# A change to a kernel

A Trainium2 kernel in Tile. Each change is traced through the code before it is run; then its result is given, and at the end why.

## The inputs

From the reference program:

~~~python
D_MODEL = 2048
BATCH = 1
SEQ = 256
DEPTH = 2
N_MIXERS = 2
N_CONF = (DEPTH + 1) // 2
N_MAMBA = DEPTH // 2
CONF_KERNEL = 31
D_FF = 4 * D_MODEL
MB_EXPAND = 2
D_INNER = MB_EXPAND * D_MODEL
MB_HEADDIM = 64
MB_HEADS = D_INNER // MB_HEADDIM
MB_GROUPS = 8
MB_HPG = MB_HEADS // MB_GROUPS
MB_STATE = 128
MB_CONV = 4
MB_CHUNK = 128
MB_CONV_CH = D_INNER + 2 * MB_GROUPS * MB_STATE
MB_IN_COLS = 2 * D_INNER + 2 * MB_GROUPS * MB_STATE + MB_HEADS
EPS = 1e-6
kernel_name = "hybrid_conformer_conv_mamba2_ssd_adaln"
_drawn_inputs = setup_inputs
def setup_inputs(seed: int = 0) -> dict:
    key = jax.random.key(seed)
    ks = jax.random.split(key, 32)
    f32 = jnp.float32
    def nrm(k, shape, scale):
        return jax.random.normal(k, shape, f32) * scale
    dt0 = jnp.exp(jax.random.uniform(ks[20], (N_MAMBA, MB_HEADS), f32, np.log(1e-3), np.log(1e-1)))
    dt_bias = dt0 + jnp.log(-jnp.expm1(-dt0))
    a_log = jnp.log(jax.random.uniform(ks[21], (N_MAMBA, MB_HEADS), f32, 1.0, 16.0))
    return {
        "x": nrm(ks[0], (BATCH, SEQ, D_MODEL), 1.0),
        "c": nrm(ks[1], (BATCH, D_MODEL), 1.0),
        "w_mod": nrm(ks[2], (DEPTH, D_MODEL, 6 * D_MODEL), 0.5 * D_MODEL ** -0.5),
        "b_mod": nrm(ks[3], (DEPTH, 6 * D_MODEL), 0.02),
        "norm_mix_g": 1.0 + nrm(ks[4], (DEPTH, D_MODEL), 0.02),
        "norm_mlp_g": 1.0 + nrm(ks[5], (DEPTH, D_MODEL), 0.02),
        "final_norm_g": 1.0 + nrm(ks[6], (D_MODEL,), 0.02),
        "cf_w_pw1": nrm(ks[7], (N_CONF, D_MODEL, 2 * D_MODEL), D_MODEL ** -0.5),
        "cf_b_pw1": nrm(ks[8], (N_CONF, 2 * D_MODEL), 0.02),
        "cf_w_dw": nrm(ks[9], (N_CONF, CONF_KERNEL, D_MODEL), CONF_KERNEL ** -0.5),
        "cf_b_dw": nrm(ks[10], (N_CONF, D_MODEL), 0.02),
        "cf_ln_g": 1.0 + nrm(ks[11], (N_CONF, D_MODEL), 0.02),
        "cf_ln_b": nrm(ks[12], (N_CONF, D_MODEL), 0.02),
        "cf_w_pw2": nrm(ks[13], (N_CONF, D_MODEL, D_MODEL), D_MODEL ** -0.5),
        "cf_b_pw2": nrm(ks[14], (N_CONF, D_MODEL), 0.02),
        "mb_w_in": nrm(ks[15], (N_MAMBA, D_MODEL, MB_IN_COLS), D_MODEL ** -0.5),
        "mb_conv_w": nrm(ks[16], (N_MAMBA, MB_CONV, MB_CONV_CH), MB_CONV ** -0.5),
        "mb_conv_b": nrm(ks[17], (N_MAMBA, MB_CONV_CH), 0.02),
        "mb_dt_bias": dt_bias,
        "mb_a_log": a_log,
        "mb_d": 1.0 + nrm(ks[18], (N_MAMBA, MB_HEADS), 0.02),
        "mb_norm_g": 1.0 + nrm(ks[19], (N_MAMBA, D_INNER), 0.02),
        "mb_w_out": nrm(ks[22], (N_MAMBA, D_INNER, D_MODEL), D_INNER ** -0.5),
        "mlp_w1": nrm(ks[23], (DEPTH, D_MODEL, D_FF), D_MODEL ** -0.5),
        "mlp_w2": nrm(ks[24], (DEPTH, D_FF, D_MODEL), D_FF ** -0.5),
    }
def setup_inputs(seed=0):
    import zlib
    import numpy as np
    out = dict(_drawn_inputs(seed))
    spreads = {}
    factors = {'norm_mix_g': 6.126,
     'norm_mlp_g': 4.384,
     'final_norm_g': 7.93,
     'cf_b_pw1': 8.0,
     'cf_b_dw': 6.936,
     'cf_ln_g': 8.0,
     'cf_ln_b': 8.0,
     'cf_b_pw2': 8.0,
     'mb_conv_b': 54.687,
     'mb_d': 64.0,
     'mb_norm_g': 64.0}
    for name, (base, spread) in spreads.items():
        noise = np.random.default_rng([zlib.crc32(name.encode()), seed]).standard_normal(out[name].shape)
        drawn = base * np.exp(spread * noise) if base else spread * noise
        out[name] = __import__('jax').numpy.asarray(drawn.astype(out[name].dtype))
    for name, factor in factors.items():
        out[name] = (out[name] * factor).astype(out[name].dtype)
    return out
~~~

## The kernel

This version passes the check below. Parts that the changes do not touch are left out, as marked.

~~~python
import numpy as np
from contextlib import ExitStack, nullcontext
import concourse.bass as bass
import concourse.tile as tile
from concourse import mybir
from concourse.masks import make_identity
F32 = mybir.dt.float32
F32R = mybir.dt.float32r
AF = mybir.ActivationFunctionType
ALU = mybir.AluOpType
PSUM = bass.MemoryType.PSUM
DRAM = bass.MemoryType.DRAM
P = 128
T = 256
D = 2048
NT = D // P
FF = 8192
TAPS = 31
HEADS = 64
GROUPS = 8
Q = 128
EPS = 1e-6
NEG = -1.0e30
SH1, SC1, G1, SH2, SC2, G2 = range(6)
def spread(n, slots):
    return [(i + 1) * n // slots - i * n // slots for i in range(slots)]
AHEAD, AHEAD_IN, AHEAD_OUT = 150, 200, 300
AHEAD_EMPTY = 60
AHEAD_GLU, AHEAD_CHAIN, AHEAD_NORM = 40, 400, 200
LATER = (G1, SC2, SH2, G2)
RATE_PW1 = [1] * 16 + [0] * 4
FILL, BETWEEN = 3, 5
RATE_PW2 = spread(9, 12) + [2, 1, 2, 1]
RATE_OPEN = [1] * 9 + [0] * 3
RATE_MLP = spread(80, 116) + [0] * 50
RATE_OUT = spread(24, 32)
RATE_LAST = spread(8, 12)
RATE_MLP = spread(80, 116) + [0] * 50
RATE_OUT = spread(24, 32)
FIRST = 3
OPEN = 3
ACT_TAPS = 28
TE_ROWS = (3, 4, 5, 13, 14, 15)
LONG = T + 7
EARLY = [(0, s, 4 * g + i) for s, g in ((G1, 0), (G1, 1), (G1, 2), (SC2, 0), (SH2, 0), (SH2, 1)) for i in range(4)]
for _i in range(8):
    EARLY += [(0, *((G1, 12 + 2 * _i) if _i < 2 else (SC2, 2 * _i))), (0, SH2, 8 + _i),
              (0, *((G1, 13 + 2 * _i) if _i < 2 else (SC2, 2 * _i + 1)))]
PE_GROUPS = {(0, SH2, g) for g in range(4)}
WAIT = 3
_FIELDS = [
    ("c", 16), ("b_mod", 192), ("norm_mix_g", 32), ("norm_mlp_g", 32), ("final_g", 16),
    ("b_pw1", 32), ("w_dw", 16 * TAPS), ("b_dw", 16), ("ln_g", 16), ("ln_b", 16), ("b_pw2", 16),
    ("conv_w", 48 * 4), ("conv_b", 48), ("d_skip", 32), ("norm_g", 32), ("dt_bias", 1), ("a_log", 1),
]
OFF = {}
_o = 0
for _n, _w in _FIELDS:
    OFF[_n] = _o
    _o += _w
NPAR = _o
def _cols(v):
    return np.asarray(v).reshape(-1, P).T
def _tiles(w, cols=512, kt=4):
    k, n = w.shape
    return np.ascontiguousarray(
        w.reshape(k // (kt * P), kt, P, n // cols, cols).transpose(3, 0, 2, 1, 4))
def layout(inp):
    a = {n: np.asarray(v) for n, v in inp.items()}
    f = np.float32
    head = np.zeros((P, 2), f)
    head[:HEADS, 0] = a["mb_dt_bias"].reshape(-1)
    head[:HEADS, 1] = a["mb_a_log"].reshape(-1)
    order = np.arange(D).reshape(NT, P)
    for ct in TE_ROWS:
        order[ct] = order[ct].reshape(32, 4).T.reshape(-1)
    order = order.reshape(-1)
    par = np.concatenate([
        _cols(a["c"]), _cols(a["b_mod"]), _cols(a["norm_mix_g"]), _cols(a["norm_mlp_g"]),
        _cols(a["final_norm_g"]), _cols(a["cf_b_pw1"]),
        a["cf_w_dw"][0].reshape(TAPS, NT, P).transpose(2, 1, 0).reshape(P, -1),
        *(_cols(np.asarray(a[n]).reshape(-1)[order]) for n in ("cf_b_dw", "cf_ln_g", "cf_ln_b")), _cols(a["cf_b_pw2"]),
        a["mb_conv_w"][0].reshape(4, 48, P).transpose(2, 1, 0).reshape(P, -1),
        _cols(a["mb_conv_b"]), _cols(np.repeat(a["mb_d"].reshape(-1), 64)), _cols(a["mb_norm_g"]),
        head], axis=1)
    pw1 = a["cf_w_pw1"][0].reshape(D, 2, 8, 256).transpose(0, 2, 1, 3).reshape(D, 2 * D)
    w_in = a["mb_w_in"][0]
    z = w_in[:, :4096].reshape(D, GROUPS, 512)
    x = w_in[:, 4096:8192].reshape(D, GROUPS, 512)
    b = w_in[:, 8192:9216].reshape(D, GROUPS, 128)
    cc = w_in[:, 9216:10240].reshape(D, GROUPS, 128)
    main = np.concatenate([b, cc, x, z], axis=2).reshape(D, GROUPS * 1280)
    wdt = np.zeros((D, P), f)
    wdt[:, :HEADS] = w_in[:, 10240:]
    w2 = a["mlp_w2"].reshape(2, 4, D, D)
    wm = a["w_mod"].reshape(2, D, 6, NT, P)
    wmt = np.ascontiguousarray(wm.transpose(0, 2, 3, 4, 1))
    for l, s, g in PE_GROUPS:
        cols = wm[l, :, s, 4 * g:4 * g + 4].reshape(4, 4, P, 512)
        wmt[l, s, 4 * g:4 * g + 4] = cols.transpose(0, 2, 1, 3).reshape(4, P, D)
    taps = np.zeros((32, D), f)
    taps[:TAPS] = a["cf_w_dw"][0].reshape(TAPS, D)
    quad = np.zeros((len(TE_ROWS), 4, 32, 8, 4, 32), f)
    for i, ct in enumerate(TE_ROWS):
        w = taps[:, ct * P:(ct + 1) * P].reshape(4, 8, 32, 4)
        for p in range(32):
            quad[i, :, p, :, :, p] = w[:, :, p, :]
    return {
        "quad": quad.reshape(len(TE_ROWS), P, 8, P),
        "fg": np.ascontiguousarray(a["final_norm_g"].reshape(1, D)),
        "xT": np.ascontiguousarray(a["x"][0].T.reshape(4, 4, P, T).transpose(0, 2, 1, 3)),
        "crow": np.ascontiguousarray(a["c"].reshape(1, D)),
        "par": np.ascontiguousarray(par.astype(f, copy=False)),
        "wmT": wmt,
        "pw1": _tiles(pw1), "pw2": _tiles(a["cf_w_pw2"][0][order]),
        "wdt": np.ascontiguousarray(wdt.reshape(NT, P, P).transpose(1, 0, 2)),
        "win": _tiles(main),
        "wout": np.stack([_tiles(a["mb_w_out"][0][i * D:(i + 1) * D]) for i in range(2)]),
        "w1": np.stack([_tiles(a["mlp_w1"][i]) for i in range(2)]),
        "w2": np.stack([np.stack([_tiles(w2[i, j]) for j in range(4)]) for i in range(2)]),
    }
OUT_SHAPE = (2, P, D)
def unlayout(o):
    return np.ascontiguousarray(o.reshape(1, T, D))
def lag(n):
    for _ in range(n):
        yield
class Trunk:
    def __init__(self, ctx, nc, tc, a):
        self.nc, self.tc, self.a = nc, tc, a
        pool = lambda n, **kw: ctx.enter_context(tc.tile_pool(name=n, **kw))
        self.one = pool("one", bufs=1)
        self.big = pool("big", bufs=1)
        self.wp = pool("wp", bufs=1)
        self.tp = pool("tp", bufs=2)
        self.mm = pool("mm", bufs=6, space=PSUM)
        self.ms = pool("ms", bufs=2, space=PSUM)
        self.dr = pool("dr", bufs=1, space=DRAM)
        self.uid = 0
        self.jobs = []
        self.todo = []
        self.ahead = AHEAD
        self.ring, self.rings = 0, ("wm", "hid", "hid")
        self.mod = {}
        self.rows_left = []
        self.act = None
        self.side = self.mm, "mm"
        self.prologue()
    def nm(self, s):
        self.uid += 1
        return f"{s}_{self.uid}"
    def t(self, tag, shape, dt=F32, bufs=None):
        kw = {} if bufs is None else {"bufs": bufs}
        return self.tp.tile(shape, dt, tag=tag, name=self.nm(tag), **kw)
    def b(self, tag, shape, dt=F32, bufs=4):
        return self.big.tile(shape, dt, tag=tag, name=self.nm(tag), bufs=bufs)
    def bank(self, pool, tag):
        return pool.tile([P, 512], F32, tag=tag, name=self.nm(tag))
    def col(self, field, i, n=1):
        o = OFF[field] + i
        return self.par[:, o:o + n]
    def const(self, name, shape):
        return self.one.tile(shape, F32, tag=name, name=name)
    def prologue(self):
        nc, a = self.nc, self.a
        self.h = [self.b("h", [P, 4, T]) for _ in range(4)]
        self.par = self.const("par", [P, NPAR])
        scb = self.const("scb", [P, D])
        self.scb = scb
        self.ones = self.const("ones", [P, P])
        nc.gpsimd.memset(self.ones, 1.0)
        row = self.b("wm", [1, D], bufs=2)
        nc.sync.dma_start(out=row, in_=a["crow"])
        nc.scalar.dma_start(out=self.par, in_=a["par"])
        for g in range(4):
            nc.sync.dma_start(out=self.h[g], in_=a["xT"][g])
        for i in range(4):
            ps = self.bank(self.mm, "mm")
            nc.tensor.matmul(ps, lhsT=self.ones[:1, :], rhs=row[:, i * 512:(i + 1) * 512], start=True, stop=True)
            nc.scalar.activation(out=scb[:, i * 512:(i + 1) * 512], in_=ps, func=AF.Silu)
        self.scol = self.const("scol", [P, NT])
        nc.scalar.activation(out=self.scol, in_=self.col("c", 0, NT), func=AF.Silu)
        self.ident = self.const("ident", [P, P])
        make_identity(nc, self.ident)
        self.mask = self.const("mask", [P, Q])
        nc.gpsimd.memset(self.mask, 0.0)
        nc.gpsimd.affine_select(out=self.mask, in_=self.mask, pattern=[[1, Q]],
                                compare_op=ALU.is_ge, fill=NEG, base=0, channel_multiplier=-1)
        self.eps = self.const("eps", [P, 1])
        nc.gpsimd.memset(self.eps, EPS)
        self.xpad = self.const("xpad", [P, 5 * (3 + T)])
        self.sel = self.t("bT", [P, T], bufs=1)[:, :P]
        nc.gpsimd.memset(self.sel, 0.0)
        for t in range(4):
            nc.gpsimd.memset(self.sel[32 * t:32 * t + 1, :], 1.0)
    def mod_tile(self, layer, seg, kg):
        key = (layer, seg, kg)
        if key not in self.mod:
            self.mod[key] = self.one.tile([P, 4], F32, tag=f"mod{layer}{seg}{kg}",
                                          name=f"mod{layer}{seg}{kg}")
        return self.mod[key]
    def gemv(self, layer, seg, ct, parts=((0, 4),)):
        nc = self.nc
        self.ring += 1
        tag = self.rings[self.ring % len(self.rings)]
        w = self.b(tag, [P, D], bufs=4 if tag == "hid" else 2)
        self.stream(w, self.a["wmT"][layer, seg, ct])
        g, i = divmod(ct, 4)
        m = self.mod_tile(layer, seg, g)
        if (layer, seg, g) in PE_GROUPS:
            if i == 0:
                while len(self.rows_left) > 1:
                    self.columns()
                self.row_sums = self.bank(*self.side)
            for t in range(4):
                kt = 4 * i + t
                self.pe = nc.tensor.matmul(
                    self.row_sums[32 * t:32 * t + 32, :], lhsT=self.scol[:, kt:kt + 1].broadcast_to([P, 32]),
                    rhs=w[:, t * 512:(t + 1) * 512], start=i == 0, stop=i == 3, skip_group_check=True).ins
            if i == 3:
                row = self.t("t2", [P, 512], bufs=3)
                with self.tc.issue_after(self.act):
                    nc.scalar.copy(out=row, in_=self.row_sums)
                self.rows_left.append([self.row_sums, row, m, layer, seg, g, 0])
            return
        self.sum = nc.vector.scalar_tensor_tensor(out=w, in0=w, scalar=1.0, in1=self.scb, op0=ALU.mult,
                                                  op1=ALU.mult, accum_out=m[:, i:i + 1]).ins
        for i0, i1 in parts:
            if i + 1 == i1:
                self.mod_done(layer, seg, g, i0, i1)
    def columns(self):
        nc = self.nc
        ps, row, m, layer, seg, g, _ = self.rows_left.pop(0)
        with self.tc.issue_after(self.pe):
            for j in range(4):
                nc.tensor.transpose(ps[:, j * P:(j + 1) * P], row[:, j * P:(j + 1) * P], self.ident)
        four = ps.rearrange("p (j a i) -> p j a i", j=4, a=4)[:, :, :, 0]
        nc.vector.reduce_sum(out=m, in_=four, axis=mybir.AxisListType.X)
        self.mod_done(layer, seg, g)
    def mod_done(self, layer, seg, kg, i0=0, i1=4):
        nc = self.nc
        m = self.mod_tile(layer, seg, kg)[:, i0:i1]
        n = i1 - i0
        b = self.col("b_mod", (layer * 6 + seg) * NT + 4 * kg + i0, n)
        g = self.col("norm_mix_g" if seg == SC1 else "norm_mlp_g", layer * NT + 4 * kg + i0, n)
        if (layer, seg, kg) in ((0, SC1, 3), (0, SH1, 3)):
            nc.vector.tensor_add(m, m, b)
# ... lines 248 to 250 left out
        nc.gpsimd.tensor_tensor(out=m, in0=m, in1=b, op=ALU.add)
        if seg in (SC1, SC2):
            nc.gpsimd.tensor_scalar(out=m, in0=m, scalar1=1.0, scalar2=1.0, op0=ALU.add, op1=ALU.mult)
            nc.gpsimd.tensor_tensor(out=m, in0=m, in1=g, op=ALU.mult)
    def queue_mod(self, layer, *segs):
        self.jobs += [(layer, s, ct) for s in segs for ct in range(NT)]
    def pump(self, n):
        for _ in range(n):
            if self.jobs:
                self.gemv(*self.jobs.pop(0))
        for v in self.rows_left:
            v[-1] += 1
        if self.rows_left and self.rows_left[0][-1] > WAIT:
            self.columns()
    def need(self, layer, *segs, kg=3):
        while any(j[0] == layer and j[1] in segs and j[2] < 4 * kg + 4 for j in self.jobs):
            self.pump(1)
        while any(v[3] == layer and v[4] in segs and v[5] <= kg for v in self.rows_left):
            self.columns()
    def stream(self, dst, src):
        self.tc.keep_in_program_order(self.nc.sync.dma_start(out=dst, in_=src))
    def load_w(self, src):
        w = self.wp.tile([P, 4, 512], F32, tag="w32", name=self.nm("w32"), bufs=3)
        self.stream(w, src)
        return w
    def split_half(self, w, i, hi_after=None, lo_after=None):
        nc = self.nc
        s = slice(2 * i, 2 * i + 2)
        wh = self.wp.tile([P, 2, 512], F32R, tag="wh", name=self.nm("wh"), bufs=3)
        wl = self.wp.tile([P, 2, 512], F32R, tag="wl", name=self.nm("wl"), bufs=3)
        after = lambda v: self.tc.issue_after(v) if v else nullcontext()
        with after(hi_after):
            nc.scalar.copy(out=wh, in_=w[:, s, :])
        with after(lo_after):
            nc.vector.tensor_tensor(out=wl, in0=w[:, s, :], in1=wh.bitcast(F32), op=ALU.subtract)
        return wh, wl
    def split_w(self, w, done=(), after=(None, None), lo_after=None):
        done = list(done) or [self.split_half(w, 0, None, lo_after)]
        return done + [self.split_half(w, 1, *after)]
    def products(self, bank, w, x, k, t, cs, single, start, stop):
        def mm(out, lhsT, rhs, **kw):
            self.pe = self.nc.tensor.matmul(out, lhsT=lhsT, rhs=rhs, skip_group_check=True, **kw).ins
        wh, wl = w
        if single:
            mm(bank, wh[:, k, cs], x[:, t, :T], start=start, stop=False)
            mm(bank, wh[:, k, cs], x[:, t, T:], start=False, stop=False)
            mm(bank, wl[:, k, cs], x[:, t, :T], start=False, stop=stop)
        else:
            mm(bank, wh[:, k, cs], x[:, t, :], start=start, stop=False)
            mm(bank[:, T:], wl[:, k, cs], x[:, t, :T], start=False, stop=stop)
    def block(self, src, rhs, evac, pump=None, single=False, ahead=None, after=(None, None)):
        banks = [self.bank(self.mm, "mm") for _ in range(4)]
        if single:
            banks = [v[:, :T] for v in banks]
        for g in range(4):
            w = self.load_w(src[g])
            if pump:
                with nullcontext() if g else self.tc.issue_after(self.evac):
# ... lines 309 to 311 left out
            for i, hl in enumerate(parts):
                for j in range(4):
# ... lines 314 to 319 left out
                    if j % 2:
                        self.step()
    def block_t(self, src, rhs, evac, pump=None):
        banks = [self.bank(self.mm, "mm") for _ in range(2)]
        mm = self.nc.tensor.matmul
# ... lines 325 to 346 left out
    def step(self):
        while self.todo:
            try:
                return next(self.todo[0])
            except StopIteration:
                self.todo.pop(0)
    def outer(self, srcs, make, evac, pump, there=()):
        there = list(there)
        banks = [[self.bank(self.mm, "mm") for _ in range(2)] for _ in srcs]
# ... lines 356 to 374 left out
    def total(self, parts):
        if len(parts) == 1:
            return parts[0]
        s = self.t("lo", [P, T], bufs=2)
        self.nc.scalar.copy(out=s, in_=parts[0])
        self.nc.vector.tensor_add(s, parts[1], s)
        return s
    def split_x(self, dst, t, src, bias=None):
        nc = self.nc
        hi, lo = dst[:, t, :T], dst[:, t, T:]
        if bias is None:
            self.hi = nc.scalar.copy(out=hi, in_=src).ins
            ins = nc.vector.tensor_tensor(out=lo, in0=src, in1=hi.bitcast(F32), op=ALU.subtract)
        else:
            self.hi = nc.scalar.activation(out=hi, in_=src, func=AF.Identity, bias=bias).ins
            ins = nc.vector.scalar_tensor_tensor(out=lo, in0=src, scalar=bias, in1=hi.bitcast(F32),
                                                 op0=ALU.add, op1=ALU.subtract)
        return ins.ins
    def rstd_bcast(self, sums, n):
        nc = self.nc
        r = self.rstd_cols(sums, n)
        dg = self.t("diag", [P, 2, P], bufs=1)
        self.dg = nc.vector.tensor_tensor(
            out=dg, in0=self.ident.rearrange("p (o k) -> p o k", o=1).broadcast_to([P, 2, P]),
            in1=r.rearrange("p (q o) -> p q o", o=1).broadcast_to([P, 2, P]), op=ALU.mult).ins
        ps = self.bank(self.ms, "ms")[:, :T]
        nc.tensor.matmul(ps, lhsT=self.ones, rhs=dg.rearrange("p q k -> p (q k)"), start=True, stop=True)
        return ps
    def rstd_cols(self, sums, n):
        nc = self.nc
        ps = self.bank(self.ms, "ms")
        for i, s in enumerate(sums):
            for q in range(2):
                nc.tensor.matmul(ps[:, q:q + 1], lhsT=s[:, q * P:(q + 1) * P], rhs=self.ones[:, :1],
                                 start=i == 0 and q == 0, stop=i == len(sums) - 1, skip_group_check=True)
        r = self.t("rcol", [P, 2])
        nc.scalar.activation(out=r, in_=ps[:, :2], func=AF.Sqrt, scale=1.0 / n, bias=self.eps)
        nc.vector.reciprocal(r, r)
        return r
    def spread(self, r):
        nc = self.nc
        dg = self.t("diag", [P, 2, P], bufs=1)
        ps = self.bank(self.ms, "ms")
        for q in range(2):
            nc.vector.tensor_scalar_mul(out=dg[:, q, :], in0=self.ident, scalar1=r[:, q:q + 1])
            nc.tensor.matmul(ps[:, q * P:(q + 1) * P], lhsT=self.ones, rhs=dg[:, q, :], start=True, stop=True)
        return ps[:, :T]
    def square_sum(self, sums, src, fold=True):
        nc = self.nc
        if len(sums) == 2 and fold:
            nc.vector.tensor_add(sums[0], sums[0], sums[1])
            sums = sums[:1]
        sq = self.t("sq" if sums else "ssum", [P, T], bufs=4 if sums else 1)
        self.sq = nc.scalar.activation(out=sq, in_=src, func=AF.Square).ins
        return sums + [sq]
    def modulate(self, r, layer, sc, sh, g):
        ug = self.b("u", [P, 4, 2 * T], F32R)
        for t in range(4):
            m = self.t("nrm", [P, T], bufs=2)
            self.nc.vector.scalar_tensor_tensor(
                out=m, in0=self.h[g][:, t, :], scalar=self.mod_tile(layer, sc, g)[:, t:t + 1],
                in1=r, op0=ALU.mult, op1=ALU.mult)
            self.split = self.split_x(ug, t, m, self.mod_tile(layer, sh, g)[:, t:t + 1])
        return ug
    def conformer(self):
# ... lines 440 to 446 left out
        ps = self.bank(self.ms, "ms")[:, :T]
        for i, v in enumerate(ss):
            nc.tensor.matmul(ps, lhsT=self.ones, rhs=v, start=i == 0, stop=i == NT - 1)
        r = self.t("t2", [P, T], bufs=3)
        nc.scalar.activation(out=r, in_=ps, func=AF.Sqrt, scale=1.0 / D, bias=self.eps)
        room = [self.b("u", [P, 8 * T]) for _ in range(4)]
        u = [v[:, :4 * T].rearrange("p (k t) -> p k t", k=4) for v in room]
        W = T + TAPS
        vpad = [v[:, 4 * T + i * W:4 * T + (i + 1) * W] for v in room for i in range(3)]
        for v in vpad:
            nc.gpsimd.memset(v[:, :TAPS - 1], 0.0)
            nc.gpsimd.memset(v[:, W - 1:], 0.0)
        dd = [self.b("acc", [P, 4, T], bufs=5) for _ in range(4)]
        st = {"m0": None, "sq": [], "sums": None}
        quad = self.b("acc", [P, 8, P], bufs=5)
        copies = self.xpad[:, :4 * LONG].rearrange("p (c t) -> p c t", c=4)
        parts, late = {}, []
        def vectors(g, t0, t1):
            for t in range(t0, t1):
                m = self.t("nrm", [P, T], bufs=2)
                nc.vector.scalar_tensor_tensor(
                    out=m, in0=self.h[g][:, t, :], scalar=self.mod_tile(0, SC1, g)[:, t:t + 1],
                    in1=r, op0=ALU.mult, op1=ALU.mult)
                nc.scalar.activation(out=u[g][:, t, :], in_=m, func=AF.Identity,
                                     bias=self.mod_tile(0, SH1, g)[:, t:t + 1])
        def glu(ct, bank):
            with self.tc.high_priority(AHEAD_GLU if ct < NT - 3 else AHEAD_CHAIN):
                sg = self.t("a", [P, T], bufs=3)
                st["gate"] = nc.scalar.activation(out=sg, in_=bank[:, T:], func=AF.Sigmoid,
                                                  bias=self.col("b_pw1", NT + ct)).ins
                nc.vector.scalar_tensor_tensor(out=vpad[ct % 12][:, TAPS - 1:W - 1], in0=bank[:, :T],
                                               scalar=self.col("b_pw1", ct), in1=sg, op0=ALU.add, op1=ALU.mult)
        def conv(ct):
            vp = vpad[ct % 12]
            k0, k1 = 0, ACT_TAPS
            def products(p4, k):
                for q in range(4):
                    st["tap"] = nc.scalar.activation(
                        out=p4[:, q, :], in_=vp[:, k + q:k + q + T], func=AF.Identity,
                        scale=self.col("w_dw", ct * TAPS + k + q),
                        bias=self.col("b_dw", ct) if k + q == k0 else 0.0).ins
                return p4
            four = lambda tag: self.wp.tile([P, 4, T], F32, tag=tag, name=self.nm("taps"), bufs=3)
            wide = products(four("wh"), k0)
            for k in range(k0 + 4, k1, 4):
                nc.vector.tensor_add(wide, wide, products(four("wl"), k))
            for k in range(k1, TAPS):
                o = wide[:, k % 4, :]
                nc.vector.scalar_tensor_tensor(out=o, in0=vp[:, k:k + T], scalar=self.col("w_dw", ct * TAPS + k),
                                               in1=o, op0=ALU.mult, op1=ALU.add)
            nc.vector.tensor_add(wide[:, :2, :], wide[:, :2, :], wide[:, 2:, :])
            y = wide[:, 0, :]
            nc.vector.tensor_add(y, y, wide[:, 1, :])
            return y
        def weigh(ct, w):
            self.stream(w, a["quad"][TE_ROWS.index(ct)])
        def shift(ct, r):
            for i in range(4):
                dst, src = r[32 * i:32 * i + 32], vpad[ct % 12][:, 8 * i:8 * i + LONG]
                if ct >= NT - 2:
                    with self.tc.high_priority(AHEAD_CHAIN):
                        nc.scalar.dma_start(out=dst, in_=src)
                else:
                    self.stream(dst, src)
        def convolve(ct, w, r):
            o = parts[ct] = self.bank(self.mm, "mm")[:, :T]
            with self.tc.issue_after(self.pe):
                for k in range(8):
                    for c in range(4):
                        self.pe = nc.tensor.matmul(o[32 * c:32 * c + 32, :], lhsT=w[:, k, 32 * c:32 * c + 32],
                                                   rhs=r[:, c, k:k + T], start=k == 0, stop=k == 7,
                                                   skip_group_check=True).ins
        def close(ct, y):
            d = dd[ct // 4][:, ct % 4, :]
            if ct == 0:
                ps = self.bank(self.ms, "ms")
                with self.tc.issue_after(self.pe):
                    nc.tensor.matmul(ps[:, :T], lhsT=self.ones, rhs=y, start=True, stop=True)
                st["m0"] = self.t("ssum", [P, T], bufs=1)
                nc.scalar.mul(out=st["m0"], in_=ps[:, :T], mul=1.0 / P)
            if ct in parts:
                self.sub = nc.vector.scalar_tensor_tensor(out=d, in0=parts[ct], scalar=self.col("b_dw", ct),
                                                          in1=st["m0"], op0=ALU.add, op1=ALU.subtract).ins
            else:
                self.sub = nc.vector.tensor_sub(d, y, st["m0"]).ins
            tag = (("sq", 4), ("lo", 2), ("nrm", 2))[0 if ct // 4 % 2 == 0 else 1 + ct % 2]
            sq = self.t(tag[0], [P, T], bufs=tag[1])
            with self.tc.high_priority(AHEAD_CHAIN if ct == NT - 1 else 0):
                self.act = nc.scalar.activation(out=sq, in_=d, func=AF.Square).ins
            st["sq"].append((d, sq))
        def moments(g):
            if g == 0:
                st["sums"] = self.bank(self.ms, "ms")
            with self.tc.issue_after(self.pe):
                for e in range(2):
                    for j in range(4):
                        nc.tensor.matmul(st["sums"][32 * j:32 * j + 32, e * T:(e + 1) * T], lhsT=self.ones[:, :32],
                                         rhs=st["sq"][4 * g + j][e], start=g == 0 and e == 0, stop=g == 2,
                                         skip_group_check=True)
        def native(blocks, done, pump=None, hook=None, row=None):
            banks = [[self.bank(self.mm, "mm") for _ in range(2)] for _ in blocks]
            ws = [None] * len(blocks)
            def load(i, g):
                if blocks == [FIRST] and g == 0:
                    ws[i] = self.b("hid", [P, 4, 512])
                    self.stream(ws[i], a["pw1"][FIRST, 0])
                else:
                    ws[i] = self.load_w(a["pw1"][blocks[i], g])
            def products(i, g, t0, t1):
                b, w = blocks[i], ws[i]
                order = [(j, t) for t in range(t0, t1) for j in range(4)] if g == 0 else [
                    (j, t) for j in (0, 2, 1, 3) for t in range(t0, t1)]
                for j, t in order:
                    o = banks[i][j % 2][:, (j // 2) * T:(j // 2 + 1) * T]
                    self.pe = nc.tensor.matmul(o, lhsT=w[:, t, j * P:(j + 1) * P], rhs=u[g][:, t, :],
                                               start=g == 0 and t == 0 and j < 2, stop=g == 3 and t == 3,
                                               skip_group_check=True).ins
                    if g == 3 and t == 3 and j >= 2:
                        done(2 * b + j - 2, banks[i][j - 2])
            if len(blocks) == 1:
                for g in range(4):
                    if hook and g == 3:
                        hook()
                    if row and g == (3 if row == 13 else 2):
                        if row < 13:
                            weigh(row, quad)
                        shift(row, copies)
                    load(0, g)
                    self.pump(pump(g))
                    if row == 13 and g >= 2:
                        late.append(self.wp.tile([P, 8, P], F32, tag="wh", name=self.nm("taps"), bufs=3))
                        weigh(12 + g, late[-1])
                    if row and g == 3:
                        convolve(row, quad, copies)
                        if row == 5:
                            weigh(13, quad)
                    products(0, g, 0, 4)
                return
            def vec(g, t):
                for s in (SC1, SH1):
                    self.gemv(0, s, 4 * g + t, ((0, 2), (2, 3), (3, 4)) if g == 3 else ((0, 4),))
            for t in range(4):
                vec(0, t)
                if t == 1:
                    with self.tc.issue_after(self.sum):
                        nc.vector.reciprocal(r, r)
            vectors(0, 0, 4)
# ... lines 594 to 603 left out
            vectors(3, 0, 2)
            vec(3, 2)
            vectors(3, 2, 3)
            for i in range(3):
                load(i, 3)
            vec(3, 3)
            vectors(3, 3, 4)
            for t0, t1 in ((0, 2), (2, 3), (3, 4)):
                for i in range(3):
                    products(i, 3, t0, t1)
        native(list(range(FIRST)), glu)
        self.jobs += EARLY
        rate = iter(RATE_PW1)
        pump = lambda g: next(rate)
        y = conv(0)
        native([FIRST], glu, pump=pump, hook=lambda: close(0, y), row=3)
        for b, rows in ((4, (1, 2, 3)), (5, (4, 6, 7)), (6, (5, 8, 9)), (7, (10, 11, 12))):
            for ct in rows:
                close(ct, None if ct in parts else conv(ct))
            if b >= 6:
                moments(b - 6)
            native([b], glu, pump=pump, row={4: 4, 5: 5, 7: 13}.get(b))
        there = [self.load_w(a["pw2"][0, 0])]
        self.side = self.ms, "ms"
        with self.tc.issue_after(self.pe):
            self.pump(FILL)
        self.rings = ("hid", "wm") if self.ring % 2 else ("wm", "hid")
        with self.tc.issue_after(st["gate"]):
            nc.scalar.activation(out=self.t("rcol", [P, 2])[:, :1], in_=self.eps, func=AF.Sqrt)
        shift(14, copies)
        copies15 = self.b("hid", [P, 4, LONG])
        shift(15, copies15)
        there.append(self.load_w(a["pw2"][1, 0]))
        close(13, None)
        convolve(14, late[0], copies)
        moments(2)
        rows = self.t("t2", [P, 2 * T], bufs=3)
        nc.scalar.copy(out=rows, in_=st["sums"])
        ps = self.bank(self.mm, "mm")
        def direct(i, first=False):
            for e in range(2):
                self.pe = nc.tensor.matmul(ps[:, e * T:(e + 1) * T], lhsT=self.ones, rhs=st["sq"][i][e],
                                           start=first and e == 0, stop=i == NT - 1, skip_group_check=True).ins
        with self.tc.issue_after(self.pe):
            direct(12, first=True)
            direct(13)
        convolve(15, late[1], copies15)
        close(14, None)
        close(15, None)
        tap, d15 = st["tap"], self.sub
        with self.tc.issue_after(self.pe):
            nc.tensor.matmul(ps, lhsT=self.sel, rhs=rows, start=False, stop=False, skip_group_check=True)
        with self.tc.high_priority(AHEAD_CHAIN):
            direct(14)
            direct(15)
            mean, var, msq = (self.t("a", [P, T], bufs=3) for _ in range(3))
# ... lines 660 to 663 left out
            nc.vector.tensor_scalar_max(out=var, in0=var, scalar1=0.0)
            root = nc.scalar.activation(out=var, in_=var, func=AF.Sqrt, bias=self.eps).ins
            wide = lambda v: v.rearrange("p (o l) -> p o l", o=1).broadcast_to([P, 4, T])
            nc.vector.tensor_sub(dd[0], dd[0], wide(mean))
            nc.vector.reciprocal(var, var)
            v = []
        def normed(g):
            with self.tc.high_priority(AHEAD_NORM if g else AHEAD_CHAIN):
                vg = self.b("u", [P, 4, 2 * T], F32R)
                if g:
                    with self.tc.issue_after(self.split):
                        nc.vector.tensor_sub(dd[g], dd[g], wide(mean))
                        nc.vector.tensor_mul(dd[g], dd[g], wide(var))
                for t in range(4):
# ... lines 678 to 680 left out
                    st["silu"] = nc.scalar.activation(out=d, in_=d, func=AF.Silu, scale=self.col("ln_g", ct),
                                                      bias=self.col("ln_b", ct)).ins
                    self.split = self.split_x(vg, t, d)
                if g == 0:
                    self.act = self.hi
                v.append(vg)
        normed(0)
        with self.tc.high_priority(AHEAD_CHAIN):
            half = self.split_half(there[0], 0, tap, d15)
        with self.tc.issue_after(self.pe):
            self.pump(BETWEEN)
        there.append(self.load_w(a["pw2"][2, 0]))
        self.rings = ("wm", "hid", "hid")
        rate = iter(RATE_PW2)
        pump = lambda g: next(rate)
        res = {"ss": []}
        gate = lambda b: self.mod_tile(0, G1, b)
        def make(g):
            if g:
                normed(g)
            if g == 3:
                with self.tc.issue_after(st["silu"]):
                    nc.scalar.activation(out=self.t("rcol", [P, 2])[:, :1], in_=self.eps, func=AF.Sqrt)
                self.need(0, G1)
                for b in range(4):
                    gb = self.t("gb", [P, 4], bufs=2)
# ... lines 707 to 711 left out
        into = [self.into_h(res, b, gate) for b in range(4)]
        self.outer([a["pw2"][b] for b in range(3)], make, lambda b, j, parts: into[b](j, parts), pump,
                   there=[(there[0], [half]), (there[1], ()), (there[2], ())])
        self.block(a["pw2"][3], v, into[3], pump=pump, single=True)
        return res["ss"]
    def into_h(self, st, b, gate, after=None, acc=True):
        nc = self.nc
        g = lambda j: gate(b)[:, j:j + 1]
# ... lines 720 to 724 left out
        def evac(j, parts):
            with self.tc.high_priority(AHEAD_CHAIN if b == 3 else 0):
                for v in parts:
                    self.evac = nc.vector.scalar_tensor_tensor(out=h(j), in0=v, scalar=g(j), in1=h(j), op0=ALU.mult,
                                                               op1=ALU.add).ins
                st["ss"] = self.square_sum(st["ss"], h(j), fold=b < 3 or j < 2)
            if after:
                after(4 * b + j, h(j))
# ... lines 733 to 735 left out
        def evac(j, parts):
            if first and j == 0:
                st["acc"][b] = self.b("acc", [P, 4, T], bufs=5)
            o = st["acc"][b][:, j, :]
            for i, v in enumerate(parts):
                with self.tc.high_priority(AHEAD_EMPTY):
                    if first and i == 0:
                        nc.scalar.copy(out=o, in_=v)
                    else:
                        self.evac = nc.vector.tensor_add(o, v, o).ins
        return evac
    def into_turned(self, st, b, c, evac):
        nc = self.nc
        def add(q, bank):
            if c == 0 and q == 0:
                st["acc"][b] = self.b("acc", [P, 4, T], bufs=5)
            acc = st["acc"][b].rearrange("p (q j) t -> p q (j t)", q=2)
            with self.tc.high_priority(AHEAD_EMPTY):
                if c == 0:
                    nc.scalar.copy(out=acc[:, q, :], in_=bank)
                else:
                    self.evac = nc.vector.tensor_add(acc[:, q, :], bank, acc[:, q, :]).ins
            if c == 3 and q == 1:
                self.todo.append(back(acc))
        def back(acc):
            yield from lag(3)
            for i in range(2):
                ps = self.bank(self.ms, "ms")
                for j in (2 * i, 2 * i + 1):
                    for q in range(2):
                        o = (j % 2) * T + q * Q
                        nc.tensor.transpose(ps[:, o:o + Q], acc[:, q, j * P:(j + 1) * P], self.ident)
                yield from lag(2)
                for j in (2 * i, 2 * i + 1):
                    evac(j, [ps[:, (j % 2) * T:(j % 2 + 1) * T]])
                yield
        return add
    def mlp(self, layer, ss, pump=None, after=None, first=None):
        nc, a = self.nc, self.a
        with self.tc.high_priority(AHEAD_CHAIN):
# ... lines 776 to 780 left out
        def make(g):
            self.need(layer, SC2, SH2, kg=g)
            with self.tc.high_priority(0 if g else AHEAD_CHAIN):
                u.append(self.modulate(r, layer, SC2, SH2, g))
            return u[g]
# ... lines 786 to 854 left out
        def evac(q, bank):
            h = self.ht[q][:, b * 512:(b + 1) * 512]
            v = self.t("t2", [P, 512], bufs=3)
            nc.vector.tensor_mul(v, bank, self.gate_row[b])
            if not last:
                nc.gpsimd.tensor_tensor(out=h, in0=h, in1=v, op=ALU.add)
                return
            nc.vector.tensor_add(h, h, v)
            nc.scalar.activation(out=v, in_=h, func=AF.Square, accum_out=self.sq_row[:, q, b:b + 1])
            nc.vector.tensor_mul(h, h, self.fg_row[b])
# ... lines 865 to 934 left out
        pump = lambda g: next(rate)
# ... lines 936 to 945 left out
    def time_steps(self, u):
        nc, a = self.nc, self.a
        H = HEADS
        w = self.wp.tile([P, NT, P], F32, tag="w32", name=self.nm("w32"), bufs=3)
        self.stream(w, a["wdt"])
        bank = self.bank(self.mm, "mm")
        for i in range(2):
            s8 = slice(8 * i, 8 * i + 8)
            wh = self.wp.tile([P, 8, P], F32R, tag="wh", name=self.nm("wh"), bufs=3)
            wl = self.wp.tile([P, 8, P], F32R, tag="wl", name=self.nm("wl"), bufs=3)
# ... lines 956 to 967 left out
        slots = iter(range(8))
# ... lines 969 to 976 left out
        na = self.one.tile([H, 1], F32, tag="na", name="na")
# ... lines 978 to 1005 left out
        self.ac_d = self.dr.tile([H, T], F32, tag="ac_d", name="ac_d")
        self.eac_d = self.dr.tile([H, Q], F32, tag="eac_d", name="eac_d")
        nc.gpsimd.dma_start(out=self.ac_d, in_=ac)
        nc.gpsimd.dma_start(out=self.eac_d, in_=eac)
        ps = self.bank(self.ms, "ms")
        for i, src in enumerate((dt[:, :Q], dt[:, Q:], wend, ac[:, :Q], ac[:, Q:])):
            nc.tensor.transpose(ps[:, i * H:(i + 1) * H], src, self.ident[:H, :H])
        self.rows = self.one.tile([P, 3, H], F32, tag="rows", name="rows")
        nc.vector.tensor_copy(out=self.rows, in_=ps[:, :3 * H].rearrange("p (a h) -> p a h", a=3))
        self.nac = self.one.tile([P, 2, H], F32, tag="nac", name="nac")
        nc.vector.tensor_scalar_mul(out=self.nac, in0=ps[:, 3 * H:5 * H].rearrange("p (a h) -> p a h", a=2),
                                    scalar1=-1.0)
    def scores(self, g, c):
# ... lines 1019 to 1026 left out
        nc.scalar.copy(out=cbs, in_=cb[:, :T])
# ... lines 1028 to 1031 left out
        nc.scalar.copy(out=c["brow"], in_=br[:, :P])
# ... lines 1033 to 1036 left out
        for q, m in enumerate(c["sco"]):
            yield
            with self.tc.issue_after(c["mark"]):
                nc.vector.tensor_add(m, m, self.mask.rearrange("p (o l) -> p o l", o=1).broadcast_to([P, 8, Q]))
            for r in range(8):
# ... lines 1042 to 1048 left out
    def scan(self, g, c):
# ... lines 1050 to 1056 left out
        for q in range(2):
            xr = self.bank(self.ms, "ms")
            for j in range(4):
                nc.tensor.transpose(xr[:, j * P:(j + 1) * P], x[:, j, q * Q:(q + 1) * Q], self.ident)
            v = xr.rearrange("p (h e) -> p h e", h=8)
            if q == 0:
# ... lines 1063 to 1068 left out
        sp = self.bank(self.ms, "ms")
        nc.tensor.matmul(sp, lhsT=c["brow"], rhs=xw.rearrange("p h e -> p (h e)"), start=True, stop=True)
        state = self.t("t2", [P, 512], bufs=3)
        nc.scalar.copy(out=state, in_=sp)
        e2 = self.t("t2", [P, 4, Q], bufs=3)
        for f in range(2):
            src = self.eac_d[h0:h0 + 8, :].rearrange("(j f) l -> f j l", f=2)[f:f + 1]
            nc.gpsimd.dma_start(out=e2[64 * f:64 * f + 64], in_=src.broadcast_to([64, 4, Q]))
        yield from lag(3)
        yo = self.bank(self.ms, "ms")
        for j in range(4):
            nc.tensor.matmul(yo[:, j * P:(j + 1) * P], lhsT=state[:, j * P:(j + 1) * P], rhs=cT[:, Q:],
                             start=True, stop=True)
        nc.vector.tensor_mul(e2, yo.rearrange("p (j l) -> p j l", j=4), e2)
        for i in range(2):
            yield from lag(3)
            py = self.bank(self.ms, "ms")
            for jj in range(2):
                j = 2 * i + jj
                for f in range(2):
                    r = 2 * j + f
                    for q in range(2):
                        nc.tensor.matmul(py[64 * f:64 * f + 64, jj * T + q * Q:jj * T + (q + 1) * Q],
                                         lhsT=xd[q][:, r, :], rhs=sco[q][:, r, :], start=True, stop=True)
            for jj in range(2):
                j = 2 * i + jj
# ... lines 1095 to 1098 left out
    def gated(self, g, c):
# ... lines 1100 to 1107 left out
        r = self.rstd_cols([sq[:, 0, :]], 512)
        yield
        rs = self.spread(r)
        if g < 4:
            dst = y
        else:
            dst = self.late[g] = self.b("acc", [P, 4, T], bufs=5)
        for j in range(4):
            nc.vector.scalar_tensor_tensor(out=dst[:, j, :], in0=y[:, j, :], scalar=self.col("norm_g", 4 * g + j),
                                           in1=rs, op0=ALU.mult, op1=ALU.mult)
            if g < 4:
                self.split_x(self.out_hl[g], j, dst[:, j, :])
            if j == 1:
                yield from lag(3)
    def late_split(self):
        for g in range(4, 8):
            self.out_hl[g] = self.b("u", [P, 4, 2 * T], F32R)
            for j in range(4):
                self.split_x(self.out_hl[g], j, self.late[g][:, j, :])
                if j % 2:
                    yield
    def run(self, out):
        nc = self.nc
        ss = self.conformer()
        self.queue_mod(0, G2)
        self.queue_mod(1, SC1, SH1, *LATER)
        rate, first = iter(RATE_MLP), iter(RATE_OPEN)
        ss = self.mlp(0, ss, pump=lambda g: next(rate), first=lambda g: next(first))
        ss = self.mamba(ss)
        last = iter(RATE_LAST)
        self.mlp(1, ss, pump=lambda g: 1, first=lambda g: next(last))
        r = self.t("rcol", [P, 2])
        nc.vector.reduce_sum(out=r, in_=self.sq_row, axis=mybir.AxisListType.X)
        nc.scalar.activation(out=r, in_=r, func=AF.Sqrt, scale=1.0 / D, bias=self.eps)
        nc.vector.reciprocal(r, r)
        for i in range(2):
            for q in range(2):
                v = self.ht[q][:, i * 1024:(i + 1) * 1024]
                if q:
                    nc.scalar.mul(out=v, in_=v, mul=r[:, q:q + 1])
                else:
                    nc.vector.tensor_scalar_mul(out=v, in0=v, scalar1=r[:, q:q + 1])
                nc.sync.dma_start(out=out[q, :, i * 1024:(i + 1) * 1024], in_=v)
def build(nc, tc, a, out):
    with ExitStack() as ctx:
        Trunk(ctx, nc, tc, a).run(out)
def kernel(**inputs):
    import concourse.bacc as _bacc
    import concourse.tile as _tile
# ... lines 1157 to 1159 left out
    a = {n: nc.dram_tensor(n, v.shape, mybir.dt.from_np(v.dtype), kind="ExternalInput").ap()
         for n, v in arrays.items()}
    out = nc.dram_tensor("out", OUT_SHAPE, F32, kind="ExternalOutput").ap()
# ... lines 1163 to 1167 left out
~~~

## The check

Each version is built for the chip and then run in the instruction-level simulator with its race detector on. The run must end, and the outputs must be finite and agree with the reference within bounds. A version can fail by a data race, a semaphore race, a deadlock, NaN or inf, wrong values, a read of memory that it has not written, or a refusal by the build. The simulator fills memory that was never written with NaN and refuses most reads of bytes that still belong to an earlier tile. Tile gives a tile its slot at its first write; tiles of one tag take their slots in the order in which the code first writes them, while other ready work may be reordered; a deadlock over slots is found when the kernel is built.

## Change 1, to the kernel above

~~~diff
--- before.py
+++ after.py
@@ -29,8 +29,8 @@
 AHEAD_GLU, AHEAD_CHAIN, AHEAD_NORM = 40, 400, 200
 LATER = (G1, SC2, SH2, G2)
 RATE_PW1 = [1] * 16 + [0] * 4
-FILL, BETWEEN = 3, 5
-RATE_PW2 = spread(9, 12) + [2, 1, 2, 1]
+BETWEEN = 7
+RATE_PW2 = [1] * 16
 RATE_OPEN = [1] * 9 + [0] * 3
 RATE_MLP = spread(80, 116) + [0] * 50
 RATE_OUT = spread(24, 32)
@@ -43,9 +43,12 @@
 TE_ROWS = (3, 4, 5, 13, 14, 15)
 LONG = T + 7
 EARLY = [(0, s, 4 * g + i) for s, g in ((G1, 0), (G1, 1), (G1, 2), (SC2, 0), (SH2, 0), (SH2, 1)) for i in range(4)]
-for _i in range(8):
-    EARLY += [(0, *((G1, 12 + 2 * _i) if _i < 2 else (SC2, 2 * _i))), (0, SH2, 8 + _i),
-              (0, *((G1, 13 + 2 * _i) if _i < 2 else (SC2, 2 * _i + 1)))]
+_te = [(0, SH2, 7 + i) for i in range(9)]
+_ve = [(0, G1, 12 + i) for i in range(4)] + [(0, SC2, 4 + i) for i in range(12)]
+EARLY = EARLY[:-1]
+for _i in range(5):
+    EARLY += [_ve[2 * _i], _te[_i], _ve[2 * _i + 1]]
+EARLY += _ve[10:11] + _te[5:] + _ve[11:]
 PE_GROUPS = {(0, SH2, g) for g in range(4)}
 WAIT = 3
 _FIELDS = [
@@ -72,7 +75,7 @@
     head[:HEADS, 0] = a["mb_dt_bias"].reshape(-1)
     head[:HEADS, 1] = a["mb_a_log"].reshape(-1)
     order = np.arange(D).reshape(NT, P)
-    for ct in TE_ROWS:
+    for ct in TE_ROWS[:-2]:
         order[ct] = order[ct].reshape(32, 4).T.reshape(-1)
     order = order.reshape(-1)
     par = np.concatenate([
@@ -103,6 +106,8 @@
     quad = np.zeros((len(TE_ROWS), 4, 32, 8, 4, 32), f)
     for i, ct in enumerate(TE_ROWS):
         w = taps[:, ct * P:(ct + 1) * P].reshape(4, 8, 32, 4)
+        if ct >= NT - 2:
+            w = w.reshape(4, 8, 4, 32).transpose(0, 1, 3, 2)
         for p in range(32):
             quad[i, :, p, :, :, p] = w[:, :, p, :]
     return {
@@ -143,6 +148,7 @@
         self.ring, self.rings = 0, ("wm", "hid", "hid")
         self.mod = {}
         self.rows_left = []
+        self.spare = 1
         self.act = None
         self.side = self.mm, "mm"
         self.prologue()
@@ -209,7 +215,7 @@
         m = self.mod_tile(layer, seg, g)
         if (layer, seg, g) in PE_GROUPS:
             if i == 0:
-                while len(self.rows_left) > 1:
+                while len(self.rows_left) > self.spare:
                     self.columns()
                 self.row_sums = self.bank(*self.side)
             for t in range(4):
@@ -502,12 +508,20 @@
             self.stream(w, a["quad"][TE_ROWS.index(ct)])
         def shift(ct, r):
             for i in range(4):
-                dst, src = r[32 * i:32 * i + 32], vpad[ct % 12][:, 8 * i:8 * i + LONG]
-                if ct >= NT - 2:
-                    with self.tc.high_priority(AHEAD_CHAIN):
-                        nc.scalar.dma_start(out=dst, in_=src)
-                else:
-                    self.stream(dst, src)
+                self.stream(r[32 * i:32 * i + 32], vpad[ct % 12][:, 8 * i:8 * i + LONG])
+        def lift(ct, r):
+            for c in range(4):
+                ps = self.bank(self.mm, "mm")[:, :LONG]
+                with self.tc.issue_after(self.pe):
+                    for i in range(4):
+                        self.pe = nc.tensor.matmul(ps[32 * i:32 * i + 32, :], lhsT=self.ident[:, 32 * c:32 * c + 32],
+                                                   rhs=vpad[ct % 12][:, 8 * i:8 * i + LONG], start=True, stop=True,
+                                                   skip_group_check=True).ins
+                with self.tc.high_priority(AHEAD_CHAIN):
+                    if c % 2:
+                        nc.scalar.copy(out=r[:, c, :], in_=ps)
+                    else:
+                        nc.vector.tensor_copy(out=r[:, c, :], in_=ps)
         def convolve(ct, w, r):
             o = parts[ct] = self.bank(self.mm, "mm")[:, :T]
             with self.tc.issue_after(self.pe):
@@ -625,14 +639,12 @@
             native([b], glu, pump=pump, row={4: 4, 5: 5, 7: 13}.get(b))
         there = [self.load_w(a["pw2"][0, 0])]
         self.side = self.ms, "ms"
-        with self.tc.issue_after(self.pe):
-            self.pump(FILL)
         self.rings = ("hid", "wm") if self.ring % 2 else ("wm", "hid")
         with self.tc.issue_after(st["gate"]):
             nc.scalar.activation(out=self.t("rcol", [P, 2])[:, :1], in_=self.eps, func=AF.Sqrt)
-        shift(14, copies)
+        lift(14, copies)
         copies15 = self.b("hid", [P, 4, LONG])
-        shift(15, copies15)
+        lift(15, copies15)
         there.append(self.load_w(a["pw2"][1, 0]))
         close(13, None)
         convolve(14, late[0], copies)
@@ -1129,6 +1141,7 @@
     def run(self, out):
         nc = self.nc
         ss = self.conformer()
+        self.spare = 0
         self.queue_mod(0, G2)
         self.queue_mod(1, SC1, SH1, *LATER)
         rate, first = iter(RATE_MLP), iter(RATE_OPEN)
~~~

### Trace

1. The hunks, in order.
   - Constants: `FILL` goes, `BETWEEN = 7`, `RATE_PW2 = [1] * 16`.
   - `EARLY`: the list of modulation jobs is reordered.
   - `layout`: rows 14 and 15 leave `order`.
   - `layout`: `quad` for those two rows gets another channel order.
   - `__init__` and `gemv`: `self.spare`, 1 at first, replaces the constant in `while len(self.rows_left) > self.spare`.
   - `shift` loses its ACT-queue branch; new `lift` uses four "mm" banks per row, `self.ident`, `vpad`, `copies`/`copies15`, and ACT and DVE copies.
   - The tail of `conformer`: `self.pump(FILL)` goes; `lift(14, copies)` and `lift(15, copies15)` replace the two shifts.
   - `run`: `self.spare = 0` after the conformer.

2. Constants. The old pumps were 16 + 3 + 5 + (9 + 6) = 39; the new are 16 + 7 + 16 = 39. `RATE_PW2` had 12 + 4 = 16 entries and still has 16, so `next(rate)` is called against the same length. `FILL` is read on no printed line after the change.

3. `EARLY`. Is a job lost or doubled? The first list has 24 entries, and `EARLY[:-1]` drops (SH2, 7), which `_te[0]` brings back. `_te` is SH2 7..15 (9); `_ve` is G1 12..15 and SC2 4..15 (16). 23 + 15 + 1 + 4 + 5 = 48, as before, each job once. SH2 stays in rising order, which the running `self.row_sums` of one group requires.

4. Layout of rows 14 and 15. The old DMA took partitions 4p + c to `r[32i + p, c]`. In `lift`, `lhsT=self.ident[:, 32 * c:32 * c + 32]` selects source partition 32c + p into output partition 32i + p, and the copy puts it at `r[:, c, :]`. So `r[32i + p, c]` holds channel 32c + p.
   The weights: `w.reshape(4, 8, 4, 32).transpose(0, 1, 3, 2)` gives `w[q, k, p, c]` = tap 8q + k of channel 32c + p. Its shape is (4, 8, 32, 4), so `w[:, :, p, :]` still fills a (4, 8, 4) slice. `reshape` undoes the earlier split because a numpy reshape keeps C order. `convolve` puts output at partition 32c + p, hence channel 32c + p: natural order. `TE_ROWS[:-2]` is 3, 4, 5, 13, so `cf_b_dw`, `cf_ln_g`, `cf_ln_b` and the rows of `pw2` are natural for 14 and 15 too. `ct >= NT - 2` names the same two rows.

5. Operands of `lift`. LONG = 263 and W = 287; the last slice is 24..286, exactly inside a `vpad`. Columns 0..29 and 286 are memset and 30..285 written by `glu`, so no NaN meets a zero of the identity. The output is 263 fp32 of one bank, under 512, at partitions 0/32/64/96 with M = 32. The four `start=True` matmuls fall in four quadrants, and the Trainium skill states that a first matmul clears bits over its bank and the quadrants it writes, so none disturbs another. Even a wider clear would hurt nothing, since each matmul is a whole group. All 128 partitions are written before the copy reads `ps`. ACT and DVE may read PSUM; odd and even `c` are different banks.

6. `copies` is a view of `xpad`, read by `convolve(13, ...)` in the last `native`. The rewrite is ordered by tile tracking. `copies15` is a "hid" tile of 4 × 263 fp32, smaller than the 2048 of its tag; all four `c` parts are written by `lift(15)` before `convolve(15, ...)`.
   The vpads are 14 % 12 = 2 and 15 % 12 = 3; `done` calls `glu` inside `native([7])` before `lift` is traced.

7. "mm" slots, six. Question: can eight lift banks lock up? Before them come the two banks of block 7 and `parts[13]`, which stays until `close(13, None)`, traced after the lifts. Three slots are free for `c` = 0, 1, 2; `c` = 3 takes one that the `c` = 0 copy frees, or a block-7 bank after `glu`. Each copy needs its own four matmuls, which need `glu`; those of `lift(14)` also wait for the reads of `copies` by `convolve(13, ...)`, and those of `lift(15)` for a "hid" slot. `close(13)` needs `parts[13]` and `m0`, nothing later on PE. Then `parts[14]`, `ps`, `parts[15]` follow with at most `parts[13]` and late lifts held. `issue_after(self.pe)` points only backwards. No cycle.

8. "ms" slots, two. `st["sums"]` holds one until `nc.scalar.copy(out=rows, in_=st["sums"])`. The 16 PW1 pumps are G1 0..11 and SC2 0..3, so no PE group opens before `self.side` is ms. `pump(7)` runs SH2 0..6: group 0 opens in one slot, copies its row, enters `rows_left`; group 1 opens in the other (length 1 is not > 1) and gets three of four.
   Calls of 1: call 2 runs SH2 7 and completes group 1; group 0's counter is 1, 2, 3, 4, so call 3 runs `columns()` and frees its slot. Call 5 opens group 2 with SH2 8 while only group 1 is in `rows_left`, and that one also closes in call 5 by its counter (1, 2, 3, 4). Calls 8, 11 and 14 run SH2 9, 10, 11. At the end group 2 waits in `rows_left` and holds one slot.

9. If `need(0, G1)` pumps ahead, does the account change? G1 12..15 are done by call 6; should `make(3)` come earlier, only the order of calls moves, and an opener with two pending still pops one. The placement of pumps in `outer` is left out, and the count does not rest on it.

10. Opening of `mlp(0)`. The lines that call for r are left out; `rstd_bcast` needs one slot for its sums, released by the Sqrt, then one for the broadcast kept through `modulate`. Group 2 holds the other slot. The next PE job is SH2 12: with `spare` 0 the loop runs `columns()` on group 2 first, freeing its slot, and group 3 takes that. With 1 it could have needed a third bank; `self.spare = 0` closes that. `need(layer, SC2, SH2, kg=g)` pumps whatever jobs of groups up to g are still left by then (of SH2 12..15, SC2 11..15) before the tiles are read.

11. Streams. The sync queue keeps program order: `there[0]`, `there[1]`, seven gemv loads, `there[2]`. "hid" (four) and "wm" (two) loads wait for earlier gemvs, and one "hid" for `convolve(15)`. None of those needs `there[2]`: the PE gemvs wait only on their loads, the ms slots of step 8 and `direct(15)`. The row copies wait on `self.act`, set to `self.hi` by `normed(0)` before `BETWEEN`. "t2" has three slots; r and `rows` end before the group rows need a third.

12. The removed branch took with it two sets of ACT-queue DMAs and their waits; their consumers now wait on the lift copies. Identity products in fp32 add other terms of exactly zero. The ACT copy runs under the preloaded Sqrt set, and copy is in every set.

13. Weighing. No printed line gives a fault. The riskiest new access is the run of eight lift banks with `parts[13]` held, closed by each copy depending on nothing traced after its own matmuls; next is the ms pair at the opening of `mlp`, closed by `self.spare = 0`. Remaining doubt lies in left-out lines of `outer` and `mlp`. The forecast is that the version passes.

Verdict before the run: it passes the check (chance of passing: 86 in 100).

### Result

The version passed the check.

## Why change 1 passed

A near version deadlocked:

~~~text
DeadlockException: Deadlock detected!
Tile ms_428_3166 (needed by I-3167, InstMatmult from kernel.py::222) is waiting for a slot of tag 'ms' of pool 'ms' (bufs=2); all of that tag's slots are held by ms_311_2246, ms_413_3135.
Tile nrm_472_3579 (needed by I-3580, InstTensorScalarPtr from kernel.py::439) is waiting for a slot of tag 'nrm' of pool 'tp' (bufs=2); all of that tag's slots are held by nrm_470_3571, nrm_471_3575.
Tile wm_475_3589 (needed by I-3590, InstDMACopy from kernel.py::276) is waiting for a slot of tag 'wm' of pool 'big' (bufs=2); all of that tag's slots are held by wm_427_3163, wm_451_3380.
[cut]
~~~

From that version to this one:

~~~diff
--- before.py
+++ after.py
@@ -149,4 +149,5 @@
         self.mod = {}
         self.rows_left = []
+        self.spare = 1
         self.act = None
         self.side = self.mm, "mm"
@@ -215,5 +216,5 @@
         if (layer, seg, g) in PE_GROUPS:
             if i == 0:
-                while len(self.rows_left) > 1:
+                while len(self.rows_left) > self.spare:
                     self.columns()
                 self.row_sums = self.bank(*self.side)
@@ -1141,4 +1142,5 @@
         nc = self.nc
         ss = self.conformer()
+        self.spare = 0
         self.queue_mod(0, G2)
         self.queue_mod(1, SC1, SH1, *LATER)
~~~

The easiest place to break was the "ms" tag (`bufs=2`) at the opening of `mlp(0)`. After the sixteen calls that `RATE_PW2 = [1] * 16` allows, modulation group SH2 2 is complete, with a counter of 3. `WAIT` is 3, so it stays in `rows_left` with its bank. The broadcast that `modulate` reads as `r` takes the other bank. SH2 12 then opens group 3.

The near version tests `len(self.rows_left) > 1`. One pending group does not meet that test, so nothing is drained and group 3 asks for a third bank. In the message, ms_428_3166 (needed by a matmul) waits while ms_311_2246 and ms_413_3135 hold both slots; likely these are group 2's sums and that broadcast. Group 2's `columns()` is written only afterwards, under `issue_after(self.pe)`, where `self.pe` is now group 3's waiting matmul. The broadcast is held until later `modulate` calls, which need the columns of groups 2 and 3. The waiting nrm_472_3579, written in `modulate`, fits this.

`self.spare = 0` makes the loop run `columns()` before the new bank is asked for. Group 2's transposes and reduction then depend on nothing later, and its slot comes free. That deciding rule comes from the code and the message. Until the conformer ends `self.spare` is 1, and there the counter frees a bank in time.

The trace in hindsight. Steps 8 and 10 decided it. Step 8 recounts correctly: group 0 is drained in call 3, group 1 in call 5, and group 2 completes in call 14 and still waits after call 16. Step 10 names `self.spare = 0` and the third bank that the value 1 would need, as the near run shows. It leaves out that the later `columns()` is queued behind the waiting matmul by `issue_after(self.pe)`. Step 9 is false in one point: pumps made by `need` come on top of the sixteen rated calls, so had `make(3)` come before call 6, the count of step 8 would have moved; whether it did depends on the left-out `outer`. Step 10 rested on the left-out lines of `mlp` that obtain r. The pass settles the slot doubts of steps 7 to 11 for the build and the values of the lifted rows in the simulator; a chip was not run.

To carry over. When the rate or order of queued jobs changes, count which groups still hold a bank when the next phase takes its own, and, where the tag has no slot left for the new bank, check that the lines freeing one do not depend on the new bank's first write, whether by data or by an issue-order edge.
